# A change to a kernel

A Trainium2 kernel in raw Bass. Each change is traced through the code before it is run; then its result is given, and at the end why.

## The inputs

From the reference program:

~~~python
D_MODEL = 1024
BATCH = 1
SEQ = 1024
DEPTH = 2
CHUNK = 64
N_META = 16
HEAD_DIM = 64
N_GROUPS = 4
GROUP_W = D_MODEL // N_GROUPS
MIX_W = N_GROUPS * GROUP_W
CONV_K = 3
SWA_HEADS = GROUP_W // HEAD_DIM
SWA_KV_HEADS = SWA_HEADS // 2
SWA_GQA = SWA_HEADS // SWA_KV_HEADS
SWA_WINDOW = 128
SWA_WIN_CHUNKS = SWA_WINDOW // CHUNK
ROPE_THETA = 500000.0
ROPE_DIMS = HEAD_DIM // 4
RET_HEADS = GROUP_W // HEAD_DIM
RET_THETA = 10000.0
RET_EPS = 1e-6
RWKV_HEADS = GROUP_W // HEAD_DIM
DECAY_LORA = 32
A_LORA = 32
V_LORA = 32
G_LORA = 64
RWKV_GN_EPS = 64e-5
D_FF = 256 * round(8 * D_MODEL / 3 / 256)
LN_EPS = 1e-5
ALPHA = (2 * DEPTH) ** 0.25
BETA = (8 * DEPTH) ** -0.25
CONV_P = 3 * GROUP_W
SWA_P = SWA_HEADS * HEAD_DIM + 2 * SWA_KV_HEADS * HEAD_DIM
RET_P = 4 * GROUP_W
RWKV_SIZES = (GROUP_W, GROUP_W, GROUP_W, DECAY_LORA, A_LORA, G_LORA)
RWKV_P = sum(RWKV_SIZES)
IN_SIZES = (CONV_P, SWA_P, RET_P, RWKV_P)
IN_P = sum(IN_SIZES)
~~~

The reference program's inputs, by name, type and shape:

~~~text
x: float32 [1, 1024, 1024]
meta_tokens: float32 [16, 1024]
ln_in_g: float32 [1024]
ln_in_b: float32 [1024]
w_in: float32 [2, 1024, 3200]
conv_w: float32 [2, 3, 256]
swa_sinks: float32 [2, 4]
rwkv_mu: float32 [2, 896]
rwkv_w0: float32 [2, 256]
rwkv_w_up: float32 [2, 32, 256]
rwkv_a0: float32 [2, 256]
rwkv_a_up: float32 [2, 32, 256]
rwkv_g_up: float32 [2, 64, 256]
rwkv_k_k: float32 [2, 256]
rwkv_k_a: float32 [2, 256]
rwkv_r_k: float32 [2, 4, 64]
rwkv_gn_w: float32 [2, 256]
rwkv_gn_b: float32 [2, 256]
rwkv_v0: float32 [1, 256]
rwkv_v_down: float32 [1, 256, 32]
rwkv_v_up: float32 [1, 32, 256]
w_out: float32 [2, 1024, 1024]
ln1_g: float32 [2, 1024]
ln1_b: float32 [2, 1024]
ffn_w_up: float32 [2, 1024, 5632]
ffn_conv_w: float32 [2, 3, 5632]
ffn_w_down: float32 [2, 2816, 1024]
ln2_g: float32 [2, 1024]
ln2_b: float32 [2, 1024]
~~~

## The kernel

This version passes the check below. Parts that the changes do not touch are left out, as marked.

~~~python
from contextlib import ExitStack
import concourse.bass as bass
import numpy as np
from concourse import mybir
F32 = mybir.dt.float32
ALU = mybir.AluOpType
ACT = mybir.ActivationFunctionType
AX = mybir.AxisListType
DEPTH, D, META, SEQ = 2, 1024, 16, 1024
TOK = META + SEQ
P = 128
KD = D // P
D_FF = 2816
KF = D_FF // P
HD = 64
ALPHA = (2 * DEPTH) ** 0.25
LN_EPS, RET_EPS, GN_EPS = 1e-5, 1e-6, 64e-5
DECAY_SCALE = float(np.exp(-0.5))
TILES = [(0, META)] + [(META + P * j, P) for j in range(SEQ // P)]
NT = len(TILES)
GROUPS = 3
PER_GROUP = NT // GROUPS
CHUNKS = [(0, 348), (348, 348), (696, 344)]
NCH = len(CHUNKS)
SLOTS = 3
NEG = -1e30
LAST = 2
MIXED = ["r0", "r1", "k0", "k1", "v0", "v1", "lo"]
FEATURES = ["lo", "r0", "r1", "k0", "k1", "v0", "v1", "cc0", "cx0", "lw0", "lw1", "la0", "la1", "lg0", "lg1", "lt",
# ... lines 30 to 32 left out
DERIVED = ["lw0", "lw1", "la0", "la1", "lg0", "lg1", "lt", "lv0", "lv1", "ss0", "ss1", "bo0", "bo1",
           "pq0", "pq1", "pk0", "pk1", "tq0", "tq1", "tk"]
IN_TILES = [name for name in FEATURES if name not in DERIVED]
FI = {name: i for i, name in enumerate(FEATURES)}
NF = len(FEATURES)
NUP = 2 * KF
N_IN = len(IN_TILES)
UNIQUE = N_IN + KD + NUP + KF
USES = list(range(N_IN)) + [N_IN + k for _ in range(GROUPS) for k in range(KD)] \
    + [N_IN + KD + m for m in range(NUP)] + [N_IN + KD + NUP + k for _ in range(GROUPS) for k in range(KF)]
NUSE = len(USES)
assert NUSE % SLOTS == 0 and NT % GROUPS == 0
USE_OUT, USE_UP, USE_DOWN = N_IN, N_IN + GROUPS * KD, N_IN + GROUPS * KD + NUP
VECTOR_STEPS = 242
LEVELS = 5
LEVELS_OF = [3] + [LEVELS] * (NT - 1)
LEVEL_BASE = [sum(LEVELS_OF[j % 2:j:2]) for j in range(NT)]
NLEV_OF = [sum(LEVELS_OF[b::2]) for b in range(2)]
RWKV_LAG = 9
CHAIN = 2 * (NT - 1)
C_SIZES = dict(ident=128, eps=3, first_end=0, ones=128, permS=128, permR=128, maskML=256, lvl=LEVELS * 128, m2=128, m2T=128,
               i64=64, reset=TOK, alphaI=128, dmask=512, qdec=256, kdec=256, kdecM=256, glen=4, swmask=192,
               one=1)
C_AT = {}
for _n, _s in C_SIZES.items():
    C_AT[_n] = sum(C_SIZES[m] for m in C_AT)
NC_COLS = sum(C_SIZES.values())
P_SIZES = dict(mu=7, w0=2, a0=2, v0=2, k_k=2, k_a=2, r_k=2, gn_w=2, gn_b=2, conv=6, ffn=3 * NUP, sink=4,
               up=256, vdown=64, vup=256, ln1=2 * KD, ln2=2 * KD)
P_AT = {}
for _n, _s in P_SIZES.items():
    P_AT[_n] = sum(P_SIZES[m] for m in P_AT)
NP_COLS = sum(P_SIZES.values())
ROWS, RW = 18, TOK + 2
MIXER_END = KD * TOK
STAGE = 6400
def staggered(tile_program, count, lag, newer_first=False):
    live = []
    started = rounds = 0
    while live or started < count:
        if started < count and rounds == started * lag:
            live.insert(0 if newer_first else len(live), tile_program(started))
            started += 1
        live = [prog for prog in live if next(prog, "ended") != "ended"]
        rounds += 1
def build(nc, x, meta, weights, params, ln_in, ln_out, consts, tables, out):
    with ExitStack() as ctx:
        def sb(name, cols):
            return ctx.enter_context(nc.sbuf_tensor(name, [P, cols], F32))
        def sem(name):
            return ctx.enter_context(nc.semaphore(name))
# ... lines 84 to 91 left out
        rows = pool_[:, MIXER_END:MIXER_END + ROWS * RW].rearrange("p (k t) -> p k t", k=ROWS)
        gT = pool_[:, 0:KF * TOK].rearrange("p (k t) -> p k t", k=KF)
        stage = sb("stage", STAGE)
        con = sb("con", NC_COLS)
# ... lines 96 to 98 left out
        def flat_rows(r, n):
            return pool_[:, MIXER_END + r * RW:MIXER_END + r * RW + n]
        def c(name, n=None):
            a = C_AT[name]
            return con[:, a:a + (n or C_SIZES[name])]
        def pc(name, i=0):
            a = P_AT[name] + i
            return par[:, a:a + 1]
        def row(r, a=0, n=TOK):
            return rows[:, r, 2 + a:2 + a + n]
        ident = c("ident")
        psum = ctx.enter_context(nc.psum_tensor("psum", [P, 8, 512], F32))
        def bank(b):
            return psum[:, b, :]
        at = [0]
        def small_cols(n):
            at[0] += n
            return small[:, at[0] - n:at[0]]
# ... lines 117 to 121 left out
        def st(a, n):
            return stage[:, a:a + n]
        def rwkv_set(buf):
            return dict(
                BK=buf[:, 0:512].rearrange("p (t m k) -> p t m k", t=2, m=2),
                Vt=buf[:, 512:768],
                X=buf[:, 768:1280].rearrange("p (h k) -> p h k", h=4),
                S1=buf[:, 1280:2304].rearrange("p (h m s) -> p h m s", h=4, m=2),
                S2=buf[:, 2304:3328].rearrange("p (h m s) -> p h m s", h=4, m=2),
                TT=buf[:, 3328:4352].rearrange("p (h m s) -> p h m s", h=4, m=2),
                Y1=buf[:, 4352:4864].rearrange("p (h s) -> p h s", h=4),
                AU=buf[:, 4864:5376].rearrange("p (h s) -> p h s", h=4),
                GT=buf[:, 5376:5632].rearrange("p (c t k) -> p c t k", c=2, t=2),
                Fs=buf[:, 5632:5888].rearrange("p (c t k) -> p c t k", c=2, t=2),
                ET=buf[:, 5888:6144].rearrange("p (t s) -> p t s", t=2))
        rw = [rwkv_set(st(0, 6144)), rwkv_set(pool_[:, 2 * TOK:2 * TOK + 6144])]
        Zb = st(6144, 256).rearrange("p (b t k) -> p b t k", b=2, t=2)
        rKt = [st(1024 * b, 256) for b in range(2)]
# ... lines 140 to 144 left out
        SC = [t[:, 0:1024].rearrange("p (h s) -> p h s", h=4) for t in sets]
        PR = [t[:, 1024:2048].rearrange("p (h s) -> p h s", h=4) for t in sets]
        PT = [t[:, 2048:3072].rearrange("p (m h s) -> p m h s", m=2, h=4) for t in sets]
# ... lines 148 to 152 left out
        N = dict(
# ... lines 154 to 171 left out
        S = {name: sem(name) for name in N}
# ... lines 173 to 176 left out
        def apart(eng, value):
            eng.compute_val(value)
            eng.wait_ge(s_in, 16)
            return value
        def slot_read(i, eng, L):
            if i < USE_OUT:
                eng.wait_ge(S["feat_mm"], L * N["feat_mm"] + NCH * (FI[IN_TILES[i]] + 1))
            elif USE_UP <= i < USE_DOWN:
                eng.wait_ge(S["up_mm"], L * N["up_mm"] + NCH * (i - USE_UP + 1))
            else:
                ph, i0, K = (0, USE_OUT, KD) if i < USE_UP else (1, USE_DOWN, KF)
                gi, k = divmod(i - i0, K)
                if k >= K - LAST:
                    eng.wait_ge(S["tok_mm"], L * N["tok_mm"] + ph * NT + (gi + 1) * PER_GROUP)
                else:
                    eng.wait_ge(S["tok_k"], L * N["tok_k"] + ph * GROUPS * (KD - LAST) + gi * (K - LAST) + k + 1)
# ... lines 193 to 228 left out
        def _(g):
            g.memset(is_first, 1.0).then_inc(s_init, 1)
            g.memset(vf_[:, :], 0.0).then_inc(s_init, 1)
            g.memset(rows[:, 14:ROWS, 0:2], 0.0).then_inc(s_init, 1)
            with g.Fori(0, DEPTH) as L:
                g.memset(small[:, 390:391], 0.0).then_inc(S["stage_free"], 1)
                for j, (t0, n) in enumerate(TILES):
                    g.wait_ge(S["w_mask1"], L * N["w_mask1"] + j + 1)
                    S1, TT = rw[j % 2]["S1"], rw[j % 2]["TT"]
                    g.tensor_tensor(S1[:n, :, 1, :n], S1[:n, :, 1, :n],
                                             ident[:n, None, :n].broadcast_to([n, 4, n]), ALU.add).then_inc(S["w_unit"], 1)
                    g.wait_ge(S["w_unit"], L * N["w_unit"] + j + 1)
                    g.tensor_tensor(TT[:n, :, 1, :n], S1[:n, :, 1, :n],
                                                   c("m2T")[:n, None, :n].broadcast_to([n, 4, n]), ALU.mult).then_inc(S["w_pool"], 1)
                    g.wait_ge(S["w_t0"], L * N["w_t0"] + j + 1)
                    g.tensor_tensor(TT[:n, :, 0, :n], TT[:n, :, 0, :n],
                                                   ident[:n, None, :n].broadcast_to([n, 4, n]), ALU.add).then_inc(S["w_pool"], 2)
                g.wait_ge(S["lnp_loaded"], L * N["lnp_loaded"] + 32)
                for q, (t0, n) in enumerate(TILES):
                    if q == 0:
# ... lines 249 to 252 left out
                    g.wait_ge(S["ln_g"], L * N["ln_g"] + q)
                    g.tensor_tensor(normed, normed, lngb[:n, 1, :], ALU.add).then_inc(S["ln_b"], 1)
                    g.wait_ge(S["ln_b"], apart(g, L * N["ln_b"] + q))
                    g.dma_start(out[0, t0 - META:t0 - META + n, :], normed).then_inc(S[f"out_done{q % 3}"], 16)
# ... lines 257 to 260 left out
        def _(a):
            act = a.activation
            eps_ln, eps_ret, eps_gn = (con[:, C_AT["eps"] + i:C_AT["eps"] + i + 1] for i in range(3))
            def scaled(t0, n, gb, b=6):
                for k in range(KD):
                    ins = act(hT[:, k, t0:t0 + n], bank(b + k // 4)[:, (k % 4) * P:(k % 4) * P + n], ACT.Identity,
                              bias=gb[:, KD + k:KD + k + 1], scale=gb[:, k:k + 1])
                return ins
            a.wait_ge(s_first, 32)
            def input_tile(j):
                t0, n = TILES[j]
                a.wait_ge(s_inmv, j + 1)
                act(sd3[j % 3][:n], mv3[j % 3][:n, 1:2], ACT.Sqrt, bias=eps_ln[:n]).then_inc(s_insd, 1)
                yield
                a.wait_ge(s_inT, j + 1)
                scaled(t0, n, ln_in_sb, 4 + 2 * (j % 2)).then_inc(s_inhT, 1)
            staggered(input_tile, NT, 1, newer_first=True)
            with a.Fori(0, DEPTH) as L:
                def evac(name, r, func=ACT.Copy, bias=None, parts=P, dst=None):
                    for ch, (t0, n) in enumerate(CHUNKS):
                        a.wait_ge(S["feat_mm"], L * N["feat_mm"] + FI[name] * NCH + ch + 1)
                        d = row(r, t0, n) if dst is None else dst[:, t0:t0 + n]
                        kw = {} if bias is None else dict(bias=bias[:parts])
                        act(d[:parts], psum[:parts, ch, :n], func, **kw).then_inc(S["feat_ready"], 1)
                def heads_out(j, n, *banks):
                    for hh, b in enumerate(banks):
                        ins = act(Ybuf[:n, j * 256:(j + 1) * 256].rearrange("p (t h k) -> p t h k", t=2, h=2)[:, :, hh],
                                  b[:n, 0:128].rearrange("p (t k) -> p t k", t=2), ACT.Copy)
                    return ins
# ... lines 290 to 328 left out
                def rwkv_tile(j):
                    t0, n = TILES[j]
                    b = 4 * (j % 2)
                    BK, Vt, X, TT, AU, Fs = (rw[j % 2][name] for name in ("BK", "Vt", "X", "TT", "AU", "Fs"))
                    par_ = f"_{j % 2}"
                    a.wait_ge(S["w_tr"], L * N["w_tr"] + j + 1)
                    act(BK[:n, :, :, :], bank(b)[:n].rearrange("p (t m k) -> p t m k", t=2, m=2),
                        ACT.Copy).then_inc(S["w_trc"], 1)
                    act(Vt[:n], bank(b + 1)[:n, 0:256], ACT.Copy)
                    act(X[:n, :, 0:HD], bank(b + 1)[:n, 256:512].rearrange("p (h k) -> p h k", h=4),
                        ACT.Copy).then_inc(S["w_trc"], 1)
                    yield
                    yield
                    yield
                    for l in range(LEVELS):
                        yield
                        if l < LEVELS_OF[j]:
                            a.wait_ge(S["w_tt" + par_], L * N["w_tt" + par_] + LEVEL_BASE[j] + l + 1)
                            last = l == LEVELS_OF[j] - 1
                            m0 = 1 if last else 0
                            for i in range(2):
                                ins = act(TT[:n, 2 * i:2 * i + 2, m0:, :n],
                                          bank(b + i).rearrange("p (h m s) -> p h m s", h=2, m=2)[:n, :, m0:, :n],
                                          ACT.Copy)
                            ins.then_inc(S["w_ttc" + par_], 1)
                        if l == 0:
                            a.wait_ge(S["w_lkv"], L * N["w_lkv"] + j + 1)
                            act(X[:n, :, HD:], bank(b + 3)[:n, 0:256].rearrange("p (h k) -> p h k", h=4),
                                ACT.Copy).then_inc(S["w_lkvc"], 1)
                        yield
                    a.wait_ge(S["w_au"], L * N["w_au"] + j + 1)
                    act(AU[:n], bank(b + 2)[:n].rearrange("p (h k) -> p h k", h=4), ACT.Copy).then_inc(S["w_auc"], 1)
                    yield
                    a.wait_ge(S["w_get"], L * N["w_get"] + j + 1)
                    nch = 1 if j == 0 else 2
                    if j:
                        a.wait_ge(S["w_gt1"], L * N["w_gt1"] + j)
                    act(Fs[:, :nch], psum[:, b:b + nch, 128:256].rearrange("p c (t k) -> p c t k", t=2),
                        ACT.Copy).then_inc(S["w_fc"], 1)
                    yield
                    yield
                    if j:
                        a.wait_ge(S["w_y"], L * N["w_y"] + j)
                    heads_out(j, n, bank(b + 2), bank(b + 3)[:, 256:]).then_inc(S["w_yc"], 1)
# ... lines 373 to 395 left out
                def retention_tile(j):
                    t0, n = TILES[j]
                    a.wait_ge(S["r_kc"], L * N["r_kc"] + j + 1)
                    act(rVt[j % 2][:n], bank(j % 3)[:n, 256:512], ACT.Copy).then_inc(S["r_vc"], 1)
                    yield
                    a.wait_ge(S["r_o"], L * N["r_o"] + j + 1)
                    b = 3 + 2 * (j % 2)
                    heads_out(j, n, bank(b)[:, 256:], bank(b + 1)[:, 256:]).then_inc(S["r_oc"], 1)
# ... lines 404 to 448 left out
                def ln_root(ph, q):
                    n, i = TILES[q][1], ph * NT + q
                    a.wait_ge(S["ln_mv"], L * N["ln_mv"] + i + 1)
                    act(sd3[q % 3][:n], mv3[q % 3][:n, 1:2], ACT.Sqrt, bias=eps_ln[:n]).then_inc(S["ln_sd"], 1)
                def ln_out_T(ph, q):
                    t0, n = TILES[q]
                    at_ = P_AT["ln2" if ph else "ln1"]
                    a.wait_ge(S["ln_T"], L * N["ln_T"] + ph * NT + q + 1)
                    scaled(t0, n, par[:, at_:at_ + 2 * KD]).then_inc(S["ln_hT"], 1)
                def layer_norm(ph):
                    for gi in range(GROUPS):
                        for q in range(gi * PER_GROUP, (gi + 1) * PER_GROUP):
                            ln_root(ph, q)
                        for q in range(gi * PER_GROUP, (gi + 1) * PER_GROUP):
                            ln_out_T(ph, q)
# ... lines 464 to 479 left out
        def _(pe):
# ... lines 481 to 492 left out
            with pe.Fori(0, DEPTH) as L:
                use = [0]
                narrow = [False]
                def at(value, few=False):
                    return apart(pe, value) if narrow[0] or few else value
                def next_slot():
                    i = use[0]
                    use[0] += 1
                    pe.wait_ge(S[f"slot{i % SLOTS}_loaded"], L * N[f"slot{i % SLOTS}_loaded"] + 16 * (i // SLOTS + 1))
                    return slots[:, i % SLOTS, :]
                def chunk_free(f, ready):
                    if f >= NCH:
                        pe.wait_ge(S[ready], L * N[ready] + f - NCH + 1)
                def feature(name, pairs, parts=P):
                    for ch, (t0, n) in enumerate(CHUNKS):
                        chunk_free(FI[name] * NCH + ch, "feat_ready")
                        for k, (lhsT, rhs) in enumerate(pairs):
                            ins = mm(psum[:parts, ch, :n], lhsT, rhs[:, t0:t0 + n], start=k == 0,
                                     stop=k == len(pairs) - 1)
                        ins.then_inc(S["feat_mm"], 1)
                    return ins
                def projection_in(name):
                    w = next_slot()
                    for ch, (t0, n) in enumerate(CHUNKS):
                        chunk_free(FI[name] * NCH + ch, "feat_ready")
                        for k in range(KD):
                            ins = mm(psum[:, ch, :n], w[:, k * P:(k + 1) * P], hT[:, k, t0:t0 + n],
                                     start=k == 0, stop=k == KD - 1)
                        ins.then_inc(S["feat_mm"], 1)
# ... lines 522 to 539 left out
                for ct in range(2):
# ... lines 541 to 544 left out
                    feature(f"bo{ct}", [(c("ones"), mixT[:, 4 + ct, :])])
                def transpose(dst, src, n):
                    return pe.transpose(dst, src, ident[:n, :n])
                pe.wait_ge(S["rw_ready"], at(L * N["rw_ready"] + 2))
                def rwkv_tile(j):
                    t0, n = TILES[j]
                    few = j == 0
                    b0 = 4 * (j % 2)
                    BK, Vt, X, S1, S2, TT, Y1, AU, GT, ET = (
                        rw[j % 2][name] for name in ("BK", "Vt", "X", "S1", "S2", "TT", "Y1", "AU", "GT", "ET"))
                    par_ = f"_{j % 2}"
                    if j >= 2:
                        pe.wait_ge(S["w_znew"], at(L * N["w_znew"] + 2 * j - 3, few))
                        pe.wait_ge(S["w_yc"], at(L * N["w_yc"] + j - 1, few))
                    for ct in range(2):
                        transpose(bank(b0)[:n, ct * 256:ct * 256 + 128], row(9 + ct, t0, n), P)
# ... lines 561 to 563 left out
                    ins.then_inc(S["w_tr"], 1)
                    def scores(lhs_row, b, hh):
                        pb = 64 * hh
                        for ct in range(2):
                            dst = bank(b).rearrange("p (t m s) -> p t m s", t=2, m=2)[:n, ct, :, :n]
                            ins = mm(dst, rows[pb:pb + 64, lhs_row + ct, 2 + t0:2 + t0 + n],
                                     rows[pb:pb + 64, ct:ct + 8:7, 2 + t0:2 + t0 + n], start=True, stop=True)
                        return ins
                    scores(9, b0 + 2, 0)
                    scores(9, b0 + 3, 1).then_inc(S["w_s1"], 1)
                    yield
                    pe.wait_ge(S["w_trc"], at(L * N["w_trc"] + 2 * j + 2, few))
                    for hh in range(2):
                        pb = 64 * hh
                        for ct in range(2):
                            ins = mm(bank(b0 + hh)[:n, ct * 128:ct * 128 + n],
                                     rows[pb:pb + 64, 7 + ct, 2 + t0:2 + t0 + n],
                                     rows[pb:pb + 64, 9 + ct, 2 + t0:2 + t0 + n], start=True, stop=True)
                    ins.then_inc(S["w_n"], 1)
                    yield
                    pe.wait_ge(S["w_mask1"], at(L * N["w_mask1"] + j + 1, few))
                    scores(2, b0 + 2, 0)
                    scores(2, b0 + 3, 1).then_inc(S["w_s2"], 1)
                    yield
                    pe.wait_ge(S["w_pool"], at(L * N["w_pool"] + 3 * j + 3, few))
                    pe.wait_ge(S["w_mask2"], at(L * N["w_mask2"] + j + 1, few))
                    for l in range(LEVELS):
                        f = LEVEL_BASE[j] + l
                        if l < LEVELS_OF[j]:
                            if l:
                                pe.wait_ge(S["w_ttc" + par_], at(L * N["w_ttc" + par_] + f, few))
                            for h in range(4):
                                ins = mm(bank(b0 + 2)[:n, h * 128:h * 128 + n], S1[:n, h, 1, :n], TT[:n, h, 0, :n],
                                         start=True, stop=True)
                            ins.then_inc(S["w_y1" + par_], 1)
                        yield
                        if l < LEVELS_OF[j]:
                            pe.wait_ge(S["w_y1m" + par_], at(L * N["w_y1m" + par_] + f + 1, few))
                            for h in range(4):
                                dst = bank(b0 + h // 2).rearrange("p (h m s) -> p h m s", h=2, m=2)[:n, h % 2]
                                if l < LEVELS_OF[j] - 1:
                                    mm(dst[:, 0, :n], TT[:n, h, 1, :n], Y1[:n, h, :n], start=True, stop=True)
                                ins = mm(dst[:, 1, :n], Y1[:n, h, :n], TT[:n, h, 1, :n], start=True, stop=True)
                            ins.then_inc(S["w_tt" + par_], 1)
                        if l == 0:
                            for h in range(4):
                                ins = mm(bank(b0 + 3)[:n, h * HD:(h + 1) * HD], S2[:n, h, 1, :n],
                                         Vt[:n, h * HD:(h + 1) * HD], start=True, stop=True)
                            ins.then_inc(S["w_lkv"], 1)
                        yield
                    pe.wait_ge(S["w_ttc" + par_], at(L * N["w_ttc" + par_] + LEVEL_BASE[j] + LEVELS_OF[j], few))
                    pe.wait_ge(S["w_lkvc"], at(L * N["w_lkvc"] + j + 1, few))
                    for h in range(4):
                        ins = mm(bank(b0 + 2)[:n, h * P:(h + 1) * P], TT[:n, h, 1, :n], X[:n, h, :],
                                 start=True, stop=True)
                    ins.then_inc(S["w_au"], 1)
                    yield
                    pe.wait_ge(S["w_auc"], at(L * N["w_auc"] + j + 1, True))
# ... lines 622 to 634 left out
                    if j:
                        for h in range(4):
                            ct, pb = h // 2, 64 * (h % 2)
                            mm(bank(b0 + 3)[pb:pb + 64, ct * P:ct * P + n], AU[:n, h, 0:HD], S1[:n, h, 0, :n],
                               start=True, stop=True)
                    def y_out(h):
                        return bank(b0 + 2 + h % 2)[:, 256 * (h % 2) + h // 2 * HD:256 * (h % 2) + (h // 2 + 1) * HD]
                    for h in range(4):
                        mm(y_out(h)[:n], S2[:n, h, 0, :n], Vt[:n, h * HD:(h + 1) * HD],
                           start=h < 2, stop=False, skip_group_check=True)
                        ins = mm(y_out(h)[:n], S1[:n, h, 0, :n], AU[:n, h, HD:],
                                 start=False, stop=j == 0, skip_group_check=True)
                    ins.then_inc(S["w_get"], 1)
                    if j == 0:
                        return
# ... lines 650 to 806 left out
                def ln_transposes(ph, q):
                    t0, n = TILES[q]
                    narrow[0] = q == 0
                    i = ph * NT + q
                    pe.wait_ge(S["ln_x"], at(L * N["ln_x"] + i + 1))
                    if i:
                        pe.wait_ge(S["ln_hT"], at(L * N["ln_hT"] + i))
                    for k in range(KD):
                        ins = transpose(psum[:, 6 + k // 4, (k % 4) * P:(k % 4) * P + n],
                                        lnx[:n, q % 3, k * P:(k + 1) * P], n)
                    ins.then_inc(S["ln_T"], 1)
                    narrow[0] = False
# ... lines 819 to 828 left out
                        def accumulate(i, q, k, w):
                            t0, n = TILES[q]
                            for half in range(2):
                                ins = mm(psum[:n, 2 * i + half, :], src[:, k, t0:t0 + n],
                                         w[:, half * 512:(half + 1) * 512], start=False, stop=k == K - 1,
                                         skip_group_check=True)
                            return ins
# ... lines 836 to 875 left out
        def _(v):
# ... lines 877 to 897 left out
            with v.Fori(0, DEPTH) as L:
                steps = [0]
                def step(ins):
                    steps[0] += 1
                    return steps[0]
# ... lines 903 to 913 left out
                def short_conv(ct):
                    v.wait_ge(S["feat_ready"], L * N["feat_ready"] + NCH * (FI[f"cb{ct}"] + 1))
                    prod = rows[:, 16, :]
                    k = step(tt(row(16), row(15), row(16), ALU.mult).then_inc(S["vec"], 1))
                    v.wait_ge(S["vec"], L * N["vec"] + k)
                    y = mixT[:, ct, :]
                    k = step(ts(y, prod[:, 2:], pc("conv", 3 * ct + 2), None, ALU.mult).then_inc(S["vec"], 1))
                    for tap, off in ((1, 1), (0, 0)):
                        v.wait_ge(S["vec"], L * N["vec"] + k)
                        k = step(stt(y, prod[:, off:off + TOK], pc("conv", 3 * ct + tap), y, ALU.mult, ALU.add).then_inc(S["vec"], 1))
                    v.wait_ge(S["vec"], L * N["vec"] + k)
                    tt(y, y, row(17), ALU.mult).then_inc(S["conv_done"], 1)
# ... lines 926 to 964 left out
                    step(v.tensor_copy(PCp[:, ct, 1:2], m7[:, META - 1:META]).then_inc(S["vec"], 1))
                    step(v.tensor_copy(PCp[:, ct, 2:18], m7[:, META + 63::64]).then_inc(S["vec"], 1))
# ... lines 967 to 982 left out
                def rwkv_tile(j):
                    t0, n = TILES[j]
                    b = 4 * (j % 2)
                    S1, S2, TT, Y1, GT, ET, Fs = (rw[j % 2][name] for name in ("S1", "S2", "TT", "Y1", "GT", "ET", "Fs"))
                    par_ = f"_{j % 2}"
                    msk = c("maskML").rearrange("p (m s) -> p m s", m=2)[:n, None, :, :n].broadcast_to([n, 2, 2, n])
                    v.wait_ge(S["w_s1"], L * N["w_s1"] + j + 1)
                    for hh in range(2):
                        ins = tt(S1[:n, hh::2, :, :n],
                                 bank(b + 2 + hh).rearrange("p (t m s) -> p t m s", t=2, m=2)[:n, :, :, :n], msk, ALU.mult)
                    ins.then_inc(S["w_mask1"], 1)
                    yield
                    v.wait_ge(S["w_n"], L * N["w_n"] + j + 1)
                    for hh in range(2):
                        ins = tt(TT[:n, hh::2, 0, :n],
                                 bank(b + hh)[:, 0:256].rearrange("p (t s) -> p t s", t=2)[:n, :, :n],
                                 c("m2")[:n, None, :n].broadcast_to([n, 2, n]), ALU.mult)
                    ins.then_inc(S["w_t0"], 1)
                    yield
                    v.wait_ge(S["w_s2"], L * N["w_s2"] + j + 1)
                    for hh in range(2):
                        ins = tt(S2[:n, hh::2, :, :n],
                                 bank(b + 2 + hh).rearrange("p (t m s) -> p t m s", t=2, m=2)[:n, :, :, :n], msk, ALU.mult)
                    ins.then_inc(S["w_mask2"], 1)
                    yield
                    y1 = bank(b + 2).rearrange("p (h s) -> p h s", h=4)
                    for l in range(LEVELS):
                        if l < LEVELS_OF[j]:
                            v.wait_ge(S["w_y1" + par_], L * N["w_y1" + par_] + LEVEL_BASE[j] + l + 1)
                            lm = con[:n, C_AT["lvl"] + l * P:C_AT["lvl"] + l * P + n]
                            tt(Y1[:n, :, :n], y1[:n, :, :n], lm[:, None, :].broadcast_to([n, 4, n]),
                               ALU.mult).then_inc(S["w_y1m" + par_], 1)
                        yield
                        yield
                    yield
                    v.wait_ge(S["w_get"], L * N["w_get"] + j + 1)
                    if j == 0:
                        v.wait_ge(S["w_fc"], L * N["w_fc"] + 1)
                        v.tensor_copy(Zb[:, 1], Fs[:, 0]).then_inc(S["w_znew"], 1)
                        return
                    ci = 1 + 2 * (j - 1)
                    pcv = PCp[:, :, ci:ci + 2]
                    g3 = psum[:, b:b + 2, 0:128].rearrange("p c (t k) -> p c t k", t=2)
                    tt(GT, g3, c("i64")[:, None, None, :].broadcast_to([P, 2, 2, 64]), ALU.add).then_inc(S["w_gt1"], 1)
                    e4 = bank(b + 3)[:, 0:256].rearrange("p (t s) -> p t s", t=2)
                    k2 = step(tt(ET, e4, rows[:, 0:2, 2 + t0:2 + t0 + P], ALU.add).then_inc(S["vec"], 1))
                    v.wait_ge(S["w_gt1"], L * N["w_gt1"] + j)
                    for cc in range(2):
                        ins = tt(GT[:, cc], GT[:, cc], pcv[:, :, cc:cc + 1].broadcast_to([P, 2, 64]), ALU.mult)
                    ins.then_inc(S["w_gts"], 1)
                    v.wait_ge(S["vec"], L * N["vec"] + k2)
                    ev = ET.rearrange("p t (c s) -> p t c s", c=2)
                    for cc in range(2):
                        ins = tt(ev[:, :, cc], ev[:, :, cc], pcv[:, :, cc:cc + 1].broadcast_to([P, 2, 64]), ALU.mult)
# ... lines 1037 to 1039 left out
                    for cc in range(2):
                        v.wait_ge(S["w_z"], L * N["w_z"] + ci + cc)
                        tt(Zb[:, (ci + cc + 1) % 2], bank(b)[:, 0:128].rearrange("p (t k) -> p t k", t=2), Fs[:, cc],
                           ALU.add).then_inc(S["w_znew"], 1)
                        if cc == 0:
                            yield
                staggered(rwkv_tile, NT, RWKV_LAG)
                Y3 = Ybuf.rearrange("p (g k) -> p g k", k=HD)
                def b36(t):
                    return t[:, :, None].broadcast_to([P, 36, HD])
                v.wait_ge(S["w_yc"], L * N["w_yc"] + NT)
                k = step(v.tensor_reduce(s1, Y3, AX.X, ALU.add).then_inc(S["vec"], 1))
# ... lines 1052 to 1151 left out
                    k = step(v.tensor_reduce(mx[:n], SC_[:n], AX.X, ALU.max).then_inc(S["vec"], 1))
# ... lines 1153 to 1222 left out
def constants():
    con = np.zeros((P, NC_COLS), np.float64)
    def put(name, a):
        a = np.asarray(a, np.float64).reshape(a.shape[0], -1)
        con[:a.shape[0], C_AT[name]:C_AT[name] + a.shape[1]] = a
# ... lines 1228 to 1238 left out
            rotS[b + d, b + d + HD // 8] = 1
    put("permR", rotR)
    put("permS", rotS)
    same = t // 64 == s // 64
    put("maskML", np.stack([(s >= t) & same, (s > t) & same], 1) * 1.0)
    lv = []
    for l in range(LEVELS):
        b = 2 << l
        lv.append(((t // (2 * b) == s // (2 * b)) & (t % (2 * b) >= b) & (s % (2 * b) < b)) + np.eye(P))
    put("lvl", np.stack(lv, 1))
    m2 = ((t // 2 == s // 2) & (t > s)) * 1.0
    put("m2", m2)
    put("m2T", m2.T + np.eye(P))
    put("i64", np.eye(HD)[i % HD])
    reset = np.ones((P, TOK))
    reset[:, 0] = 0
# ... lines 1255 to 1267 left out
    put("eps", np.tile([LN_EPS, RET_EPS, GN_EPS], (P, 1)))
    put("one", np.ones((P, 1)))
    pos = np.arange(TOK, dtype=np.float32)
    def rope(dim, theta):
        inv = (1.0 / (np.float32(theta) ** (np.arange(0, dim, 2, dtype=np.float32) / np.float32(dim)))).astype(np.float32)
        ang = (pos[None, :] * inv[:, None]).astype(np.float32).astype(np.float64)
        return np.cos(ang), np.sin(ang)
# ... lines 1275 to 1282 left out
def lay_out(i):
    a = {k: np.asarray(v) for k, v in i.items()}
    G = 256
# ... lines 1286 to 1290 left out
        tag, ct = (name, 0) if name in ("lo", "sk", "sv") else (name[:-1], int(name[-1]))
# ... lines 1292 to 1301 left out
    def put(name, v):
        p[:, :v.shape[1], P_AT[name]:P_AT[name] + v.shape[2]] = v
    def cols(v):
        return v.reshape(DEPTH, -1, P).transpose(0, 2, 1)
# ... lines 1306 to 1322 left out
    con, tables = constants()
    return dict(x=a["x"], meta=a["meta_tokens"], weights=w, params=p, ln_in=ln_in, ln_out=ln_out, consts=con, tables=tables)
def kernel(**inputs):
    import concourse.bacc as bacc
    from concourse.bass_utils import run_bass_kernel_spmd
    nc = bacc.Bacc("TRN2", target_bir_lowering=False, num_devices=1)
    arrays = {f"in_{k}": np.ascontiguousarray(v) for k, v in lay_out(inputs).items()}
    args = [nc.dram_tensor(k, v.shape, F32, kind="ExternalInput").ap() for k, v in arrays.items()]
    out = nc.dram_tensor("out_0", (1, SEQ, D), F32, kind="ExternalOutput").ap()
    build(nc, *args, out)
    r = run_bass_kernel_spmd(nc, [arrays], core_ids=[0])
    return r.results[0]["out_0"]
~~~

## The check

Each version is built for the chip and then run in the instruction-level simulator with its race detector on. The run must end, and the outputs must be finite and agree with the reference within bounds. A version can fail by a data race, a semaphore race, a deadlock, NaN or inf, wrong values, a read of memory that it has not written, or a refusal by the build. The simulator fills memory that was never written with NaN and refuses most reads of bytes that still belong to an earlier tile. The race detector takes semaphore waits and drains, with what follows from them, as order. Queue order serves between TensorE's matmuls and transposes, except in the row-tile case below; on another engine it does not order a compute instruction's write after an earlier compute instruction's read, whatever the distance. It also counts as data races, when nothing orders them, two engines on one PSUM bank and 32-partition quadrant, reads included; two matmuls from different row tiles of one tiling mode into one bank and quadrant; and two Pool instructions in which different Q7 cores both read or both write the same 16 partitions, the cores being counted from each operand's start partition. A wait on an engine's compute instruction covers its earlier compute instructions. Most reads of SBUF or PSUM bytes last written under another tensor's name are refused, padding included.

## Change 1, to the kernel above

~~~diff
--- before.py
+++ after.py
@@ -50,7 +50,7 @@
 NLEV_OF = [sum(LEVELS_OF[b::2]) for b in range(2)]
 RWKV_LAG = 9
 CHAIN = 2 * (NT - 1)
-C_SIZES = dict(ident=128, eps=3, first_end=0, ones=128, permS=128, permR=128, maskML=256, lvl=LEVELS * 128, m2=128, m2T=128,
+C_SIZES = dict(ident=128, eps=3, first_end=0, ones=128, permS=128, permR=128, maskML=2 * 64, lvl=LEVELS * 64, m2=64, m2T=64,
                i64=64, reset=TOK, alphaI=128, dmask=512, qdec=256, kdec=256, kdecM=256, glen=4, swmask=192,
                one=1)
 C_AT = {}
@@ -126,14 +126,16 @@
                 BK=buf[:, 0:512].rearrange("p (t m k) -> p t m k", t=2, m=2),
                 Vt=buf[:, 512:768],
                 X=buf[:, 768:1280].rearrange("p (h k) -> p h k", h=4),
-                S1=buf[:, 1280:2304].rearrange("p (h m s) -> p h m s", h=4, m=2),
-                S2=buf[:, 2304:3328].rearrange("p (h m s) -> p h m s", h=4, m=2),
-                TT=buf[:, 3328:4352].rearrange("p (h m s) -> p h m s", h=4, m=2),
-                Y1=buf[:, 4352:4864].rearrange("p (h s) -> p h s", h=4),
-                AU=buf[:, 4864:5376].rearrange("p (h s) -> p h s", h=4),
-                GT=buf[:, 5376:5632].rearrange("p (c t k) -> p c t k", c=2, t=2),
-                Fs=buf[:, 5632:5888].rearrange("p (c t k) -> p c t k", c=2, t=2),
-                ET=buf[:, 5888:6144].rearrange("p (t s) -> p t s", t=2))
+                S1=buf[:, 1280:1792].rearrange("p (h m s) -> p h m s", h=4, m=2),
+                S2=buf[:, 1792:2304].rearrange("p (h m s) -> p h m s", h=4, m=2),
+                TT=buf[:, 2304:2816].rearrange("p (h m s) -> p h m s", h=4, m=2),
+                Y1=buf[:, 2816:3072].rearrange("p (h s) -> p h s", h=4),
+                AU=buf[:, 3072:3584].rearrange("p (h s) -> p h s", h=4),
+                GT=buf[:, 3584:3840].rearrange("p (c t k) -> p c t k", c=2, t=2),
+                Fs=buf[:, 3840:4096].rearrange("p (c t k) -> p c t k", c=2, t=2),
+                ET=buf[:, 4096:4352].rearrange("p (t s) -> p t s", t=2))
+        def chunks_of(n):
+            return [(cc, min(n, HD), slice(HD * cc, HD * cc + min(n, HD))) for cc in range(max(n // HD, 1))]
         rw = [rwkv_set(st(0, 6144)), rwkv_set(pool_[:, 2 * TOK:2 * TOK + 6144])]
         Zb = st(6144, 256).rearrange("p (b t k) -> p b t k", b=2, t=2)
         rKt = [st(1024 * b, 256) for b in range(2)]
@@ -235,14 +237,15 @@
                 for j, (t0, n) in enumerate(TILES):
                     g.wait_ge(S["w_mask1"], L * N["w_mask1"] + j + 1)
                     S1, TT = rw[j % 2]["S1"], rw[j % 2]["TT"]
-                    g.tensor_tensor(S1[:n, :, 1, :n], S1[:n, :, 1, :n],
-                                             ident[:n, None, :n].broadcast_to([n, 4, n]), ALU.add).then_inc(S["w_unit"], 1)
+                    w = min(n, HD)
+                    g.tensor_tensor(S1[:n, :, 1, :w], S1[:n, :, 1, :w],
+                                             c("i64")[:n, None, :w].broadcast_to([n, 4, w]), ALU.add).then_inc(S["w_unit"], 1)
                     g.wait_ge(S["w_unit"], L * N["w_unit"] + j + 1)
-                    g.tensor_tensor(TT[:n, :, 1, :n], S1[:n, :, 1, :n],
-                                                   c("m2T")[:n, None, :n].broadcast_to([n, 4, n]), ALU.mult).then_inc(S["w_pool"], 1)
+                    g.tensor_tensor(TT[:n, :, 1, :w], S1[:n, :, 1, :w],
+                                                   c("m2T")[:n, None, :w].broadcast_to([n, 4, w]), ALU.mult).then_inc(S["w_pool"], 1)
                     g.wait_ge(S["w_t0"], L * N["w_t0"] + j + 1)
-                    g.tensor_tensor(TT[:n, :, 0, :n], TT[:n, :, 0, :n],
-                                                   ident[:n, None, :n].broadcast_to([n, 4, n]), ALU.add).then_inc(S["w_pool"], 2)
+                    g.tensor_tensor(TT[:n, :, 0, :w], TT[:n, :, 0, :w],
+                                                   c("i64")[:n, None, :w].broadcast_to([n, 4, w]), ALU.add).then_inc(S["w_pool"], 2)
                 g.wait_ge(S["lnp_loaded"], L * N["lnp_loaded"] + 32)
                 for q, (t0, n) in enumerate(TILES):
                     if q == 0:
@@ -346,11 +349,9 @@
                             a.wait_ge(S["w_tt" + par_], L * N["w_tt" + par_] + LEVEL_BASE[j] + l + 1)
                             last = l == LEVELS_OF[j] - 1
                             m0 = 1 if last else 0
-                            for i in range(2):
-                                ins = act(TT[:n, 2 * i:2 * i + 2, m0:, :n],
-                                          bank(b + i).rearrange("p (h m s) -> p h m s", h=2, m=2)[:n, :, m0:, :n],
-                                          ACT.Copy)
-                            ins.then_inc(S["w_ttc" + par_], 1)
+                            w = min(n, HD)
+                            act(TT[:n, :, m0:, :w], bank(b).rearrange("p (h m s) -> p h m s", h=4, m=2)[:n, :, m0:, :w],
+                                ACT.Copy).then_inc(S["w_ttc" + par_], 1)
                         if l == 0:
                             a.wait_ge(S["w_lkv"], L * N["w_lkv"] + j + 1)
                             act(X[:n, :, HD:], bank(b + 3)[:n, 0:256].rearrange("p (h k) -> p h k", h=4),
@@ -548,7 +549,7 @@
                 pe.wait_ge(S["rw_ready"], at(L * N["rw_ready"] + 2))
                 def rwkv_tile(j):
                     t0, n = TILES[j]
-                    few = j == 0
+                    few = True
                     b0 = 4 * (j % 2)
                     BK, Vt, X, S1, S2, TT, Y1, AU, GT, ET = (
                         rw[j % 2][name] for name in ("BK", "Vt", "X", "S1", "S2", "TT", "Y1", "AU", "GT", "ET"))
@@ -564,10 +565,12 @@
                     ins.then_inc(S["w_tr"], 1)
                     def scores(lhs_row, b, hh):
                         pb = 64 * hh
+                        dst = bank(b)[:, 0:256].rearrange("p (t m s) -> p t m s", t=2, m=2)
                         for ct in range(2):
-                            dst = bank(b).rearrange("p (t m s) -> p t m s", t=2, m=2)[:n, ct, :, :n]
-                            ins = mm(dst, rows[pb:pb + 64, lhs_row + ct, 2 + t0:2 + t0 + n],
-                                     rows[pb:pb + 64, ct:ct + 8:7, 2 + t0:2 + t0 + n], start=True, stop=True)
+                            for cc, w, cs in chunks_of(n):
+                                a0 = 2 + t0 + 64 * cc
+                                ins = mm(dst[cs, ct, :, :w], rows[pb:pb + 64, lhs_row + ct, a0:a0 + w],
+                                         rows[pb:pb + 64, ct:ct + 8:7, a0:a0 + w], start=True, stop=True)
                         return ins
                     scores(9, b0 + 2, 0)
                     scores(9, b0 + 3, 1).then_inc(S["w_s1"], 1)
@@ -576,9 +579,10 @@
                     for hh in range(2):
                         pb = 64 * hh
                         for ct in range(2):
-                            ins = mm(bank(b0 + hh)[:n, ct * 128:ct * 128 + n],
-                                     rows[pb:pb + 64, 7 + ct, 2 + t0:2 + t0 + n],
-                                     rows[pb:pb + 64, 9 + ct, 2 + t0:2 + t0 + n], start=True, stop=True)
+                            for cc, w, cs in chunks_of(n):
+                                a0 = 2 + t0 + 64 * cc
+                                ins = mm(bank(b0 + hh)[cs, ct * HD:ct * HD + w], rows[pb:pb + 64, 7 + ct, a0:a0 + w],
+                                         rows[pb:pb + 64, 9 + ct, a0:a0 + w], start=True, stop=True)
                     ins.then_inc(S["w_n"], 1)
                     yield
                     pe.wait_ge(S["w_mask1"], at(L * N["w_mask1"] + j + 1, few))
@@ -593,29 +597,34 @@
                             if l:
                                 pe.wait_ge(S["w_ttc" + par_], at(L * N["w_ttc" + par_] + f, few))
                             for h in range(4):
-                                ins = mm(bank(b0 + 2)[:n, h * 128:h * 128 + n], S1[:n, h, 1, :n], TT[:n, h, 0, :n],
-                                         start=True, stop=True)
+                                for cc, w, cs in chunks_of(n):
+                                    ins = mm(bank(b0 + 2)[cs, h * HD:h * HD + w], S1[cs, h, 1, :w], TT[cs, h, 0, :w],
+                                             start=True, stop=True)
                             ins.then_inc(S["w_y1" + par_], 1)
                         yield
                         if l < LEVELS_OF[j]:
                             pe.wait_ge(S["w_y1m" + par_], at(L * N["w_y1m" + par_] + f + 1, few))
+                            dst = bank(b0).rearrange("p (h m s) -> p h m s", h=4, m=2)
                             for h in range(4):
-                                dst = bank(b0 + h // 2).rearrange("p (h m s) -> p h m s", h=2, m=2)[:n, h % 2]
                                 if l < LEVELS_OF[j] - 1:
-                                    mm(dst[:, 0, :n], TT[:n, h, 1, :n], Y1[:n, h, :n], start=True, stop=True)
-                                ins = mm(dst[:, 1, :n], Y1[:n, h, :n], TT[:n, h, 1, :n], start=True, stop=True)
+                                    for cc, w, cs in chunks_of(n):
+                                        mm(dst[cs, h, 0, :w], TT[cs, h, 1, :w], Y1[cs, h, :w], start=True, stop=True)
+                                for cc, w, cs in chunks_of(n):
+                                    ins = mm(dst[cs, h, 1, :w], Y1[cs, h, :w], TT[cs, h, 1, :w], start=True, stop=True)
                             ins.then_inc(S["w_tt" + par_], 1)
                         if l == 0:
                             for h in range(4):
-                                ins = mm(bank(b0 + 3)[:n, h * HD:(h + 1) * HD], S2[:n, h, 1, :n],
-                                         Vt[:n, h * HD:(h + 1) * HD], start=True, stop=True)
+                                for cc, w, cs in chunks_of(n):
+                                    ins = mm(bank(b0 + 3)[cs, h * HD:(h + 1) * HD], S2[cs, h, 1, :w],
+                                             Vt[cs, h * HD:(h + 1) * HD], start=True, stop=True)
                             ins.then_inc(S["w_lkv"], 1)
                         yield
                     pe.wait_ge(S["w_ttc" + par_], at(L * N["w_ttc" + par_] + LEVEL_BASE[j] + LEVELS_OF[j], few))
                     pe.wait_ge(S["w_lkvc"], at(L * N["w_lkvc"] + j + 1, few))
                     for h in range(4):
-                        ins = mm(bank(b0 + 2)[:n, h * P:(h + 1) * P], TT[:n, h, 1, :n], X[:n, h, :],
-                                 start=True, stop=True)
+                        for cc, w, cs in chunks_of(n):
+                            ins = mm(bank(b0 + 2)[cs, h * P:(h + 1) * P], TT[cs, h, 1, :w], X[cs, h, :],
+                                     start=True, stop=True)
                     ins.then_inc(S["w_au"], 1)
                     yield
                     pe.wait_ge(S["w_auc"], at(L * N["w_auc"] + j + 1, True))
@@ -635,15 +644,18 @@
                     if j:
                         for h in range(4):
                             ct, pb = h // 2, 64 * (h % 2)
-                            mm(bank(b0 + 3)[pb:pb + 64, ct * P:ct * P + n], AU[:n, h, 0:HD], S1[:n, h, 0, :n],
-                               start=True, stop=True)
+                            for cc, w, cs in chunks_of(n):
+                                mm(bank(b0 + cc)[pb:pb + 64, 256 + ct * HD:256 + (ct + 1) * HD], AU[cs, h, 0:HD],
+                                   S1[cs, h, 0, :], start=True, stop=True)
                     def y_out(h):
                         return bank(b0 + 2 + h % 2)[:, 256 * (h % 2) + h // 2 * HD:256 * (h % 2) + (h // 2 + 1) * HD]
                     for h in range(4):
-                        mm(y_out(h)[:n], S2[:n, h, 0, :n], Vt[:n, h * HD:(h + 1) * HD],
-                           start=h < 2, stop=False, skip_group_check=True)
-                        ins = mm(y_out(h)[:n], S1[:n, h, 0, :n], AU[:n, h, HD:],
-                                 start=False, stop=j == 0, skip_group_check=True)
+                        for cc, w, cs in chunks_of(n):
+                            mm(y_out(h)[cs], S2[cs, h, 0, :w], Vt[cs, h * HD:(h + 1) * HD],
+                               start=h < 2, stop=False, skip_group_check=True)
+                        for cc, w, cs in chunks_of(n):
+                            ins = mm(y_out(h)[cs], S1[cs, h, 0, :w], AU[cs, h, HD:],
+                                     start=False, stop=j == 0, skip_group_check=True)
                     ins.then_inc(S["w_get"], 1)
                     if j == 0:
                         return
@@ -985,32 +997,35 @@
                     b = 4 * (j % 2)
                     S1, S2, TT, Y1, GT, ET, Fs = (rw[j % 2][name] for name in ("S1", "S2", "TT", "Y1", "GT", "ET", "Fs"))
                     par_ = f"_{j % 2}"
-                    msk = c("maskML").rearrange("p (m s) -> p m s", m=2)[:n, None, :, :n].broadcast_to([n, 2, 2, n])
+                    w = min(n, HD)
+                    msk = c("maskML").rearrange("p (m s) -> p m s", m=2)[:n, None, :, :w].broadcast_to([n, 2, 2, w])
                     v.wait_ge(S["w_s1"], L * N["w_s1"] + j + 1)
                     for hh in range(2):
-                        ins = tt(S1[:n, hh::2, :, :n],
-                                 bank(b + 2 + hh).rearrange("p (t m s) -> p t m s", t=2, m=2)[:n, :, :, :n], msk, ALU.mult)
+                        ins = tt(S1[:n, hh::2, :, :w],
+                                 bank(b + 2 + hh)[:, 0:256].rearrange("p (t m s) -> p t m s", t=2, m=2)[:n, :, :, :w],
+                                 msk, ALU.mult)
                     ins.then_inc(S["w_mask1"], 1)
                     yield
                     v.wait_ge(S["w_n"], L * N["w_n"] + j + 1)
                     for hh in range(2):
-                        ins = tt(TT[:n, hh::2, 0, :n],
-                                 bank(b + hh)[:, 0:256].rearrange("p (t s) -> p t s", t=2)[:n, :, :n],
-                                 c("m2")[:n, None, :n].broadcast_to([n, 2, n]), ALU.mult)
+                        ins = tt(TT[:n, hh::2, 0, :w],
+                                 bank(b + hh)[:, 0:128].rearrange("p (t s) -> p t s", t=2)[:n, :, :w],
+                                 c("m2")[:n, None, :w].broadcast_to([n, 2, w]), ALU.mult)
                     ins.then_inc(S["w_t0"], 1)
                     yield
                     v.wait_ge(S["w_s2"], L * N["w_s2"] + j + 1)
                     for hh in range(2):
-                        ins = tt(S2[:n, hh::2, :, :n],
-                                 bank(b + 2 + hh).rearrange("p (t m s) -> p t m s", t=2, m=2)[:n, :, :, :n], msk, ALU.mult)
+                        ins = tt(S2[:n, hh::2, :, :w],
+                                 bank(b + 2 + hh)[:, 0:256].rearrange("p (t m s) -> p t m s", t=2, m=2)[:n, :, :, :w],
+                                 msk, ALU.mult)
                     ins.then_inc(S["w_mask2"], 1)
                     yield
-                    y1 = bank(b + 2).rearrange("p (h s) -> p h s", h=4)
+                    y1 = bank(b + 2)[:, 0:256].rearrange("p (h s) -> p h s", h=4)
                     for l in range(LEVELS):
                         if l < LEVELS_OF[j]:
                             v.wait_ge(S["w_y1" + par_], L * N["w_y1" + par_] + LEVEL_BASE[j] + l + 1)
-                            lm = con[:n, C_AT["lvl"] + l * P:C_AT["lvl"] + l * P + n]
-                            tt(Y1[:n, :, :n], y1[:n, :, :n], lm[:, None, :].broadcast_to([n, 4, n]),
+                            lm = con[:n, C_AT["lvl"] + l * HD:C_AT["lvl"] + l * HD + w]
+                            tt(Y1[:n, :, :w], y1[:n, :, :w], lm[:, None, :].broadcast_to([n, 4, w]),
                                ALU.mult).then_inc(S["w_y1m" + par_], 1)
                         yield
                         yield
@@ -1023,14 +1038,16 @@
                     ci = 1 + 2 * (j - 1)
                     pcv = PCp[:, :, ci:ci + 2]
                     g3 = psum[:, b:b + 2, 0:128].rearrange("p c (t k) -> p c t k", t=2)
-                    tt(GT, g3, c("i64")[:, None, None, :].broadcast_to([P, 2, 2, 64]), ALU.add).then_inc(S["w_gt1"], 1)
-                    e4 = bank(b + 3)[:, 0:256].rearrange("p (t s) -> p t s", t=2)
-                    k2 = step(tt(ET, e4, rows[:, 0:2, 2 + t0:2 + t0 + P], ALU.add).then_inc(S["vec"], 1))
-                    v.wait_ge(S["w_gt1"], L * N["w_gt1"] + j)
+                    k2 = step(tt(GT, g3, c("i64")[:, None, None, :].broadcast_to([P, 2, 2, 64]), ALU.add).then_inc(S["vec"], 1))
+                    e4 = psum[:, b:b + 2, 256:384].rearrange("p c (t s) -> p c t s", t=2)
+                    tt(ET.rearrange("p t (c s) -> p c t s", c=2), e4,
+                       rows[:, 0:2, 2 + t0:2 + t0 + P].rearrange("p t (c s) -> p c t s", c=2),
+                       ALU.add).then_inc(S["w_gt1"], 1)
+                    v.wait_ge(S["vec"], L * N["vec"] + k2)
                     for cc in range(2):
                         ins = tt(GT[:, cc], GT[:, cc], pcv[:, :, cc:cc + 1].broadcast_to([P, 2, 64]), ALU.mult)
                     ins.then_inc(S["w_gts"], 1)
-                    v.wait_ge(S["vec"], L * N["vec"] + k2)
+                    v.wait_ge(S["w_gt1"], L * N["w_gt1"] + j)
                     ev = ET.rearrange("p t (c s) -> p t c s", c=2)
                     for cc in range(2):
                         ins = tt(ev[:, :, cc], ev[:, :, cc], pcv[:, :, cc:cc + 1].broadcast_to([P, 2, 64]), ALU.mult)
@@ -1239,16 +1256,17 @@
             rotS[b + d, b + d + HD // 8] = 1
     put("permR", rotR)
     put("permS", rotS)
-    same = t // 64 == s // 64
-    put("maskML", np.stack([(s >= t) & same, (s > t) & same], 1) * 1.0)
+    t6, s6 = t % HD, s[:, :HD]
+    e6 = (t6 == s6) * 1.0
+    put("maskML", np.stack([s6 >= t6, s6 > t6], 1) * 1.0)
     lv = []
     for l in range(LEVELS):
         b = 2 << l
-        lv.append(((t // (2 * b) == s // (2 * b)) & (t % (2 * b) >= b) & (s % (2 * b) < b)) + np.eye(P))
+        lv.append(((t6 // (2 * b) == s6 // (2 * b)) & (t6 % (2 * b) >= b) & (s6 % (2 * b) < b)) + e6)
     put("lvl", np.stack(lv, 1))
-    m2 = ((t // 2 == s // 2) & (t > s)) * 1.0
-    put("m2", m2)
-    put("m2T", m2.T + np.eye(P))
+    pair = t6 // 2 == s6 // 2
+    put("m2", (pair & (t6 > s6)) * 1.0)
+    put("m2T", (pair & (t6 < s6)) + e6)
     put("i64", np.eye(HD)[i % HD])
     reset = np.ones((P, TOK))
     reset[:, 0] = 0
~~~

### Trace

1. The diff, in order.
- `C_SIZES`: `maskML` becomes 128 columns, `lvl` 5*64, `m2` and `m2T` 64 each. Later constant offsets move.
- `rwkv_set`: S1, S2, TT are 512 columns each, Y1 256; AU, GT, Fs, ET move down. `chunks_of` is new.
- Pool: width `w`, `i64` in place of `ident`.
- ScalarE: one TT copy from `bank(b)` in place of two from b and b+1.
- TensorE: `few = True`; scores, N, Y1, TT, LKV, AU, E and Y matmuls are split by 64-row chunk; E moves from bank b0+3 to columns 256:384 of banks b0 and b0+1.
- VectorE: narrowed views; the E add reads the new place; `w_gt1` and `vec` swap instructions.
- Constants: masks are per chunk.

2. Layout. X ends at 1280. S1 1280:1792 = 4*2*64, S2 to 2304, TT to 2816, Y1 to 3072 (4*64), AU to 3584 (4*128), GT 3840, Fs 4096, ET 4352. Nothing overlaps and all of it is below 6144, so Zb is untouched.

3. `chunks_of(16)`: `max(0,1)=1`, giving (0,16,0:16). `chunks_of(128)`: (0,64,0:64) and (1,64,64:128). Tile 0 writes and reads only 16 columns. E reads `S1[cs, h, 0, :]`, all 64 columns, but only for j>0, where w=64. No unwritten column is read.

4. Constants. `np.eye(HD)[i % HD]` gives `[128,64]`, so `i` is one-dimensional. `s[:, :HD]` needs `s` as a row or a matrix, and `t` as a column if shapes are to broadcast; those definitions are left out. With `t` `[128,1]` every new array is `[128,64]`. In-chunk masks: old `s>=t & same` restricted to a chunk equals `s6>=t6`. The old `m2.T` is pair & (s>t), which is the new `t6<s6`. Old levels have 2b at most 64, so all were inside a chunk. Same values.

5. Scores. Chunk 1 of tile 1: `a0 = 2+16+64 = 82`, lhs `[64,64]`, rhs `[64,2,64]`, out `dst[64:128, ct, :, :64]`. Reader: `bank(b+2+hh)[:,0:256]` as (t m s), same view. N: written at `ct*HD`, read as `[:,0:128]` (t s). Shapes agree. Row tile is pb=64*hh and the bank is b0+2+hh (or b0+hh for N), so a bank sees one row tile within a phase.

6. Do chunk matmuls put two row tiles into one bank and quadrant? Y1, TT, LKV, AU: chunk cc reads partitions 64cc onward and writes partitions 64cc onward. Row tile 0 goes to quadrants 0-1, row tile 64 to quadrants 2-3, so inside a phase they are disjoint.

7. Across phases. Second `scores(2, b0+2, 0)` writes quadrants 2-3 of b0+2 from row tile 0; Y1 writes them from row tile 64. Between them stands `w_mask2`, which VectorE gives after `w_s2`. LKV in b0+3 quadrants 0-1 (row tile 0) follows scores hh=1 (row tile 64) behind the same wait. TT into b0 follows N there: `w_pool` at 3j+3 needs `w_t0`, given after `w_n`. AU in b0+2 has the same chunk pairing as Y1. Semaphores close each change of row tile.

8. G and F. Their matmuls are left out; VectorE reads them as `psum[:, b:b+2, 0:128]` and ScalarE as `[.., 128:256]`, one bank per chunk. E uses `bank(b0+cc)`, rows `cs`, output pb: row tile cc only in bank b0+cc. TT earlier put row tile 64 into quadrants 2-3 of b0, whereas E for cc=0 puts row tile 0 there. Before E, TensorE has waited on `w_ttc` and `w_auc`, which follow those matmuls. Columns: TT filled all 512 of b0 and its last copy is done by `w_ttc`; G and F use 0:256, E uses 256:384. Nothing live is overwritten, and E starts and stops each product at once.

9. Y accumulation. For h=0, start is on for chunk 0 and chunk 1. The Trainium skill's PSUM page says a starting matmul clears bits over the bank in the quadrants written: chunk 0 clears 0-1, chunk 1 clears 2-3, each before its own S1/AU addition. h=2 comes without start on fresh columns, whose bits are clear, and overwrites. h=1 and h=3 do the same in b0+3. The sum is right. LKV's old bits in b0+3 are cleared by h=1's start, and its data was copied before `w_lkvc`.

10. Later Z products into y (left out) would use the row tile of the head, e.g. 64 for h=1 into quadrants 0-1 of b0+3, where chunk 0 came from row tile 0. They need ET, which VectorE scales only after `w_get`, the increment on the last Y matmul. The data dependence supplies a wait, though its line is not printed.

11. Could ScalarE and VectorE now collide in banks b and b+1? VectorE reads G, then E, both there. ScalarE reads F after `w_gt1 >= L*N + j`. Left on the G add, the increment would let F's copy meet the E add. The diff has moved it: the E add now carries `w_gt1`, and waiting on it covers the G add. Tile 0 has no VectorE read. Closed by the moved `.then_inc(S["w_gt1"], 1)`.

12. VectorE's own hazards. GT in-place multiply waits on `vec` at k2, now the G add. ET multiply waits on `w_gt1` at L*N+j, the E add. One `step` before and after, so 242 holds; `w_gt1` is still 8 per layer. Z writes bank b columns 0:128 after scaled GT: `w_gts` is later on VectorE than the E add.

13. Tile reuse. Tile j's transposes wait for `w_znew` 2j-3 in tile-index form: for j=2, 1; for j=3, 3; j=8, 13. All zone reads of tile j-2 in b and b+1, E included, precede its last increment.

14. ScalarE copy: `TT[:n, :, m0:, :w]` from `bank(b)` as h=4, m=2; one increment of `w_ttc` per level, as before. TensorE writes both m or only m=1 on the last level, matching `m0`. Bank b+1 is no longer used by the levels.

15. Pool: operands start at partition 0, SBUF only; S1 add follows `w_mask1`, TT product follows `w_unit`. Core sharing is unchanged.

16. Moved SBUF bytes against earlier users: Pool's TT write follows VectorE's `w_mask1`; S2, Y1 and AU writes come later in that chain. BK, Vt, X did not move. After the phase, VectorE waits for `w_yc` NT. The retention set addresses are left out.

17. `few = True` only adds a value computation and a satisfied `s_in` wait. E operands: `e4` is `[P,2,2,64]`, one PSUM input, output and rows view alike; legal.

18. Forecast: no fault found. The riskiest access is E in banks b0 and b0+1 beside G and F, closed by `w_gt1` moving to the E add. The remaining doubt lies in the unprinted G, F and Z matmuls and in the shapes of `t` and `s`. A pass is expected.

Verdict before the run: it passes the check (chance of passing: 85 in 100).

### Result

The version passed the check. It also gave the right result on a Trainium2 chip.

## Why change 1 passed

A near version failed with a data race:

~~~text
PsumBankConflict: PSUM bank conflict (core 0): Activation READ(psum) and the earlier DVE READ(psum) both use PSUM bank 4, partitions 0-31, and nothing orders them: the earlier instruction is DVE instruction #146 and engine Activation is only synchronized with DVE instructions through #145.
Prior Instruction I-10848 : DVE TensorTensor out=[dt.float32@pool_set+6176:[[27076, 128], [64, 2], [128, 2], [1, 64]]] in=[dt.float32@psum_set+2304:[[4096, 128], [512, 2], [1, 128]], dt.float32@pool_set+8338:[[27076, 128], [64, 2], [1042, 2], [1, 64]]] op=AluOpType.add  update:S[vec]++1
[cut]
~~~

From that version to this one:

~~~diff
--- before.py
+++ after.py
@@ -1039,14 +1039,14 @@
                     pcv = PCp[:, :, ci:ci + 2]
                     g3 = psum[:, b:b + 2, 0:128].rearrange("p c (t k) -> p c t k", t=2)
-                    tt(GT, g3, c("i64")[:, None, None, :].broadcast_to([P, 2, 2, 64]), ALU.add).then_inc(S["w_gt1"], 1)
+                    k2 = step(tt(GT, g3, c("i64")[:, None, None, :].broadcast_to([P, 2, 2, 64]), ALU.add).then_inc(S["vec"], 1))
                     e4 = psum[:, b:b + 2, 256:384].rearrange("p c (t s) -> p c t s", t=2)
-                    k2 = step(tt(ET.rearrange("p t (c s) -> p c t s", c=2), e4,
-                                 rows[:, 0:2, 2 + t0:2 + t0 + P].rearrange("p t (c s) -> p c t s", c=2),
-                                 ALU.add).then_inc(S["vec"], 1))
-                    v.wait_ge(S["w_gt1"], L * N["w_gt1"] + j)
+                    tt(ET.rearrange("p t (c s) -> p c t s", c=2), e4,
+                       rows[:, 0:2, 2 + t0:2 + t0 + P].rearrange("p t (c s) -> p c t s", c=2),
+                       ALU.add).then_inc(S["w_gt1"], 1)
+                    v.wait_ge(S["vec"], L * N["vec"] + k2)
                     for cc in range(2):
                         ins = tt(GT[:, cc], GT[:, cc], pcv[:, :, cc:cc + 1].broadcast_to([P, 2, 64]), ALU.mult)
                     ins.then_inc(S["w_gts"], 1)
-                    v.wait_ge(S["vec"], L * N["vec"] + k2)
+                    v.wait_ge(S["w_gt1"], L * N["w_gt1"] + j)
                     ev = ET.rearrange("p t (c s) -> p t c s", c=2)
                     for cc in range(2):
~~~

The change moves the E product from bank `b0 + 3` into columns 256:384 of banks `b0` and `b0+1`, where G and F already lie. VectorE therefore reads E from the two banks that ScalarE's `Fs` copy reads. Disjoint columns do not help: the Trainium skill's PSUM page counts two engines on one bank and 32-partition quadrant as a collision, reads included.

For j>0 ScalarE starts that copy after `a.wait_ge(S["w_gt1"], L * N["w_gt1"] + j)`. In this version `w_gt1` is incremented by the E add, the second of VectorE's two PSUM reads, and a wait on it covers the G add before it.

The near version left `w_gt1` on the G add and `vec` on the E add. Its message names that pair: the earlier instruction is a DVE `TensorTensor` add reading `psum_set+2304` with `update:S[vec]++1`, DVE instruction #146, while Activation was synchronized only through #145; both use bank 4, partitions 0-31. Swapping the increments also swaps VectorE's own waits: the `GT` scaling waits on `vec` at `k2`, the `ET` scaling on `w_gt1`.

In the kernel before the change the same increments were safe, since `e4` lay in `bank(b + 3)`, which the `Fs` copy does not read.

The trace in hindsight. The forecast was right, and step 11 decided it: it names the G/E reads against the `Fs` copy and the moved increment. The counts in step 13 hold: the wait is `2 * j - 3`, which gives 1, 3 and 13 for j=2, 3 and 8, and the count 3 is reached by tile 1's second Z add, which follows its E add on VectorE. Steps 4, 8, 10 and 16 rested on left-out lines (`t` and `s`, the G, F and Z matmuls, retention addresses); the pass settles them for the simulator, and the chip gave the right result.

To carry over. When a PSUM result moves into a bank that another engine reads, check that the semaphore releasing that engine covers the last earlier read of the bank by the first engine, whatever columns each reads.
